# A change to a kernel

A Trainium2 kernel in Tile for eight cores. Each change is traced through the code before it is run; then its result is given, and at the end why.

## The reference

~~~python
import jax
import jax.numpy as jnp
from jax import lax
import numpy as np
D_MODEL = 2048
BATCH = 1
SEQ = 256
DEPTH = 1
GRID_W = 64
CTX_LEN = 256
HEAD_DIM = 128
N_Q_HEADS = 16
N_KV_HEADS = 4
Q_PER_KV = N_Q_HEADS // N_KV_HEADS
ATTN_WIDTH = N_Q_HEADS * HEAD_DIM
KV_WIDTH = N_KV_HEADS * HEAD_DIM
N_FOURIER_GROUPS = 4
FOURIER_GROUP_DIM = 256
FOURIER_WIDTH = N_FOURIER_GROUPS * FOURIER_GROUP_DIM
N_BRANCHES = 2
Q_END = ATTN_WIDTH
K_END = Q_END + KV_WIDTH
V_END = K_END + KV_WIDTH
F_END = V_END + FOURIER_WIDTH
IN_WIDTH = F_END + N_BRANCHES * D_MODEL
D_FF = 4 * D_MODEL
N_MOD = 6
Q_BLOCK = 128
ROPE_THETA = 10000.0
ROPE_AXIS_PAIRS = HEAD_DIM // 4
EPS = 1e-6
kernel_name = 'hybrid_gqa_fnet_adaln_prefix_block'
def rmsnorm(x, g):
    xf = x.astype(jnp.float32)
    xf = xf * lax.rsqrt(jnp.mean(xf * xf, axis=-1, keepdims=True) + EPS)
    return (xf * g.astype(jnp.float32)).astype(x.dtype)
def modulate(h, shift, scale):
    return h * (1 + scale) + shift
def axial_rope_tables(rows):
    inv = 1.0 / (ROPE_THETA ** (jnp.arange(ROPE_AXIS_PAIRS, dtype=jnp.float32) / ROPE_AXIS_PAIRS))
    row_ang = jnp.arange(rows, dtype=jnp.float32)[:, None] * inv
    col_ang = jnp.arange(GRID_W, dtype=jnp.float32)[:, None] * inv
    ang = jnp.concatenate([
        jnp.broadcast_to(row_ang[:, None, :], (rows, GRID_W, ROPE_AXIS_PAIRS)),
        jnp.broadcast_to(col_ang[None, :, :], (rows, GRID_W, ROPE_AXIS_PAIRS))], axis=-1)
    ang = ang.reshape(rows * GRID_W, 2 * ROPE_AXIS_PAIRS)
    return jnp.cos(ang), jnp.sin(ang)
def apply_rope(x, cos, sin):
    xf = x.astype(jnp.float32).reshape(x.shape[:-1] + (HEAD_DIM // 2, 2))
    x1, x2 = xf[..., 0], xf[..., 1]
    c = cos[None, :, None, :]
    s = sin[None, :, None, :]
    out = jnp.stack([x1 * c - x2 * s, x1 * s + x2 * c], axis=-1)
    return out.reshape(x.shape).astype(x.dtype)
def heads(t, n_heads):
    return t.reshape(t.shape[0], t.shape[1], n_heads, HEAD_DIM)
def block_attention(q, k, v):
    b, n = q.shape[0], q.shape[1]
    nblk = n // Q_BLOCK
    qb = q.reshape(b, nblk, Q_BLOCK, N_KV_HEADS, Q_PER_KV, HEAD_DIM).transpose(1, 0, 2, 3, 4, 5)
    scale = HEAD_DIM ** -0.5
    def one_block(q_blk):
        s = jnp.einsum('bqhgd,bkhd->bhgqk', q_blk, k).astype(jnp.float32) * scale
        p = jax.nn.softmax(s, axis=-1).astype(v.dtype)
        return jnp.einsum('bhgqk,bkhd->bqhgd', p, v)
    o = lax.map(one_block, qb)
    return o.transpose(1, 0, 2, 3, 4, 5).reshape(b, n, ATTN_WIDTH)
def fourier_mix(u):
    b, n = u.shape[0], u.shape[1]
    ug = u.astype(jnp.float32).reshape(b, n, N_FOURIER_GROUPS, FOURIER_GROUP_DIM)
    f = jnp.fft.fft2(ug, axes=(1, 3), norm='ortho').real
    return f.reshape(b, n, FOURIER_WIDTH).astype(u.dtype)
def merge_branches(attn_o, four_in, gate_logits, w_attn_o, w_fourier, w_out):
    a = attn_o @ w_attn_o
    f = fourier_mix(four_in) @ w_fourier
    g_a, g_f = jnp.split(gate_logits, N_BRANCHES, axis=-1)
    return (jax.nn.sigmoid(g_a) * a + jax.nn.sigmoid(g_f) * f) @ w_out
def sq_relu_mlp(h, w1, w2):
    return jnp.square(jax.nn.relu(h @ w1)) @ w2
def setup_float32(seed: int = 0) -> dict:
    key = jax.random.key(0)
    ks = jax.random.split(key, 17)
    def nrm(k, shape, scale):
        return jax.random.normal(k, shape, dtype=jnp.float32) * scale
    return {
        'x': nrm(ks[0], (BATCH, SEQ, D_MODEL), 1.0),
        'c': nrm(ks[1], (BATCH, D_MODEL), 1.0),
        'ctx': nrm(ks[2], (BATCH, CTX_LEN, D_MODEL), 1.0),
        'c_ctx': nrm(ks[3], (D_MODEL,), 1.0),
        'w_ada': nrm(ks[4], (DEPTH, D_MODEL, N_MOD * D_MODEL), 0.5 * D_MODEL ** -0.5),
        'b_ada': nrm(ks[5], (DEPTH, N_MOD * D_MODEL), 0.02),
        'norm1_g': 1.0 + nrm(ks[6], (DEPTH, D_MODEL), 0.02),
        'w_in': nrm(ks[7], (DEPTH, D_MODEL, IN_WIDTH), D_MODEL ** -0.5),
        'q_norm_g': 1.0 + nrm(ks[8], (DEPTH, HEAD_DIM), 0.02),
        'k_norm_g': 1.0 + nrm(ks[9], (DEPTH, HEAD_DIM), 0.02),
        'w_attn_o': nrm(ks[10], (DEPTH, ATTN_WIDTH, D_MODEL), ATTN_WIDTH ** -0.5),
        'w_fourier': nrm(ks[11], (DEPTH, FOURIER_WIDTH, D_MODEL), FOURIER_WIDTH ** -0.5),
        'w_out': nrm(ks[12], (DEPTH, D_MODEL, D_MODEL), D_MODEL ** -0.5),
        'norm2_g': 1.0 + nrm(ks[13], (DEPTH, D_MODEL), 0.02),
        'w1': nrm(ks[14], (DEPTH, D_MODEL, D_FF), D_MODEL ** -0.5),
        'w2': nrm(ks[15], (DEPTH, D_FF, D_MODEL), D_FF ** -0.5),
        'final_norm_g': 1.0 + nrm(ks[16], (D_MODEL,), 0.02),
    }
def reference_float32(x, c, ctx, c_ctx, w_ada, b_ada, norm1_g, w_in, q_norm_g, k_norm_g,
              w_attn_o, w_fourier, w_out, norm2_g, w1, w2, final_norm_g):
    n_lat = x.shape[1]
    ROWS = n_lat // GRID_W
    cos, sin = axial_rope_tables(ROWS)
    xc = ctx
    for l in range(DEPTH):
        need_ctx_out = l < DEPTH - 1
        w_in_l = w_in[l]
        mod = jax.nn.silu(c) @ w_ada[l] + b_ada[l]
        mod_c = jax.nn.silu(c_ctx) @ w_ada[l] + b_ada[l]
        sh1, sc1, g1, sh2, sc2, g2 = jnp.split(mod[:, None, :], N_MOD, axis=-1)
        csh1, csc1, cg1, csh2, csc2, cg2 = jnp.split(mod_c, N_MOD, axis=-1)
        h = modulate(rmsnorm(x, norm1_g[l]), sh1, sc1)
        hc = modulate(rmsnorm(xc, norm1_g[l]), csh1, csc1)
        p = h @ w_in_l
        q = apply_rope(rmsnorm(heads(p[..., :Q_END], N_Q_HEADS), q_norm_g[l]), cos, sin)
        k = apply_rope(rmsnorm(heads(p[..., Q_END:K_END], N_KV_HEADS), k_norm_g[l]), cos, sin)
        v = heads(p[..., K_END:V_END], N_KV_HEADS)
        kc = rmsnorm(heads(hc @ w_in_l[:, Q_END:K_END], N_KV_HEADS), k_norm_g[l])
        vc = heads(hc @ w_in_l[:, K_END:V_END], N_KV_HEADS)
        k_all = jnp.concatenate([k, kc], axis=1)
        v_all = jnp.concatenate([v, vc], axis=1)
        o = block_attention(q, k_all, v_all)
        y = merge_branches(o, p[..., V_END:F_END], p[..., F_END:], w_attn_o[l], w_fourier[l], w_out[l])
        if need_ctx_out:
            qc = rmsnorm(heads(hc @ w_in_l[:, :Q_END], N_Q_HEADS), q_norm_g[l])
            pcr = hc @ w_in_l[:, V_END:]
            oc = block_attention(qc, kc, vc)
            yc = merge_branches(oc, pcr[..., :FOURIER_WIDTH], pcr[..., FOURIER_WIDTH:],
                                w_attn_o[l], w_fourier[l], w_out[l])
            xc = xc + cg1 * yc
            hc2 = modulate(rmsnorm(xc, norm2_g[l]), csh2, csc2)
            xc = xc + cg2 * sq_relu_mlp(hc2, w1[l], w2[l])
        x = x + g1 * y
        h2 = modulate(rmsnorm(x, norm2_g[l]), sh2, sc2)
        x = x + g2 * sq_relu_mlp(h2, w1[l], w2[l])
    return rmsnorm(x, final_norm_g)
_drawn_inputs = setup_float32
def setup_float32(seed=0):
    import zlib
    import numpy as np
    out = dict(_drawn_inputs(seed))
    spreads = {}
    factors = {'ctx': 6.324,
     'norm1_g': 8.0,
     'q_norm_g': 8.0,
     'k_norm_g': 8.0,
     'norm2_g': 5.904,
     'final_norm_g': 2.914}
    for name, (base, spread) in spreads.items():
        noise = np.random.default_rng([zlib.crc32(name.encode()), seed]).standard_normal(out[name].shape)
        drawn = base * np.exp(spread * noise) if base else spread * noise
        out[name] = jnp.asarray(drawn.astype(out[name].dtype))
    for name, factor in factors.items():
        out[name] = (out[name] * factor).astype(out[name].dtype)
    return out
def setup_inputs():
    return {k: jnp.asarray(v).astype(jnp.bfloat16) for k, v in setup_float32(0).items()}
def reference(**inputs):
    out = reference_float32(**{k: v.astype(jnp.float32) for k, v in inputs.items()})
    return jax.tree.map(lambda v: v.astype(jnp.bfloat16), out)
~~~

## The kernel

This version passes the check below. Parts that the changes do not touch are left out, as marked.

~~~python
import numpy as np
import concourse.bass as bass
from concourse import mybir
from concourse.libnrt import PhysicalAddress, get_dma_mask_from_physical, logical_to_physical_core_id
AX = ("core_a", "core_b", "hbm")
BF = mybir.dt.bfloat16
F16 = mybir.dt.float16
F32 = mybir.dt.float32
ACTF = mybir.ActivationFunctionType
OP = mybir.AluOpType
EPS = 1e-6
def input_shard_spec():
    return {
        "x": (None, None, AX),
        "ctx": (None, None, AX),
        "norm1_g": (None, AX),
        "norm2_g": (None, AX),
        "final_norm_g": (AX,),
        "w_attn_o": (None, None, AX),
        "w_fourier": (None, None, AX),
        "w_out": (None, None, AX),
        "w1": (None, None, AX),
        "w2": (None, AX, None),
    }
def _tables():
    p = np.arange(128)
    ident = np.eye(128)
    perm = np.zeros((128, 128))
    for i in range(64):
        perm[2 * i + 1, 2 * i] = -1.0
        perm[2 * i, 2 * i + 1] = 1.0
    inv = 1.0 / (10000.0 ** (np.arange(32) / 32.0))
    t = np.arange(256)
    ang = np.concatenate([(t // 64)[:, None] * inv, (t % 64)[:, None] * inv], axis=1)
    cos = np.repeat(np.cos(ang), 2, axis=1).T
    sin = np.repeat(np.sin(ang), 2, axis=1).T
    th = 2.0 * np.pi * ((t[:, None] * t[None, :]) % 256) / 256.0
    C, S = np.cos(th) / 16.0, np.sin(th) / 16.0
    seq = np.concatenate([C, S], axis=1).reshape(2, 128, 512).transpose(1, 0, 2).reshape(128, 1024)
    ch = np.concatenate([C, -S], axis=1).reshape(2, 128, 512).transpose(1, 0, 2).reshape(128, 1024)
    a = np.concatenate([ident, perm], axis=1).astype(np.float16)
    ex = np.zeros((128, 2, 3))
    ex[:, 0] = [-0.5, 1.0, 0.0]
    ex[:, 1] = [0.0, 0.0, 1.0]
    through = np.concatenate([np.ones((128, 256)), np.zeros((128, 256))], axis=1)
    b = np.concatenate([cos, sin, cos, sin, through], axis=1).astype(np.float16)
    return a, ex.reshape(128, 6).astype(np.float32), b, seq.astype(np.float16), ch.astype(np.float16)
def _target(arm, r):
    ph = logical_to_physical_core_id(arm.logical - arm.logical % 8 + r, arm.node_id_4)
    pa = PhysicalAddress.from_phys(ph, node_id=arm.node_id_4)
    return dict(pid=pa.pnc, routing_id=pa.rid, dma_engine_mask=get_dma_mask_from_physical(int(arm) % 128, ph))
def kernel(tc, ins, outs):
    nc = tc.nc
    G = [list(range(8))]
    ET = mybir.EngineType
    SYNC = mybir.DependencyInfo(mybir.DependencyClass.Sync, mybir.DependencyReason.DATA)
    pid = nc.sync.partition_id()
    out = outs[0]
    ta, tex, tb, tseq, tch = [nc.inline_tensor(t, name=f"tab{i}") for i, t in enumerate(_tables())]
    def kt(ap):
        return ap.rearrange("(t p) c -> p t c", p=128)
    def after(inst, *others):
        for o in others:
            tc.add_manual_dep(inst.ins, o.ins.name, SYNC, reason="pace")
        return inst
    with (
        tc.sbuf_pool(name="sb", bufs=1) as sb,
        tc.sbuf_pool(name="wk", bufs=2) as wk,
        tc.psum_pool(name="ps", bufs=8) as psp,
        tc.manual_schedule(engines={ET.PE, ET.SP, ET.Pool, ET.DVE, ET.Activation}),
    ):
        eps_t = sb.tile([128, 1], F32, name="eps_t")
        nc.vector.memset(eps_t[:], EPS)
        one_t = sb.tile([128, 1], F32, name="one_t")
        nc.vector.memset(one_t[:], 1.0)
        ones = sb.tile([128, 128], BF, name="ones")
        nc.vector.memset(ones[:], 1.0 / 128)
        one8 = sb.tile([8, 128], BF, name="one8")
        nc.vector.memset(one8[:], 1.0)
        def power(dst, src, scale, ex, tmp, n=128):
            nc.scalar.activation(out=tmp, in_=src, func=ACTF.Ln, scale=scale, bias=eps_t[0:n])
            nc.scalar.activation(out=dst, in_=tmp, func=ACTF.Exp, scale=ex)
        def ps():
            return psp.tile([128, 512], F32, name="ps")
        mm = nc.tensor.matmul
        buf = lambda shape, dt, name, tag=None: sb.tile(shape, dt, name=name, **({"tag": tag} if tag else {}))
        xs = buf([128, 4, 256], BF, "xs")
        cst = buf([128, 256], F16, "cst")
        ident, perm = cst[:, 0:128], cst[:, 128:256]
# ... lines 90 to 102 left out
        col = pid * 256
        def load_ada1(s, h, *dep):
            after(nc.sync.dma_start(
                out=wada1[:, 8 * h:8 * h + 8, 256 * s:256 * s + 256],
                in_=kt(wada[1024 * h:1024 * h + 1024, s, bass.ds(col, 256)]),
            ), *dep)
# ... lines 109 to 114 left out
        par = pid % 2
# ... lines 116 to 127 left out
        h2_o = [buf([128, 256], BF, f"h2_o{j}") for j in range(2)]
        h2_a = [o_b[:, 2048 * j:2048 * j + 2048].bitcast(BF).rearrange("p (r f) -> p r f", r=8) for j in range(2)]
        sq2_o, sq2_a = buf([1, 256], BF, "sq2_o"), buf([8, 256], BF, "sq2_a")
        pt_v = [hx_a[:, 2048 * t:2048 * t + 2048].bitcast(BF).rearrange("p (r f) -> p r f", r=8) for t in range(2)]
        fin_o = buf([128, 2, 258], BF, "fin_o")
        nc.vector.memset(fin_o[:], 0.0)
        nc.vector.memset(hc_a[:, 4096:4128], 0.0)
        fin_v = hc_a[:].bitcast(BF).rearrange("p (t r f) -> p t r f", r=8, t=2)
        shared = [ssq_a, hx_a, hc_a, kv_a, fp_a, f_a, o_b, *m_a, sq2_a]
        with tc.collective(replica_groups=G, shared_outs=[t[:] for t in shared], sems=17) as cc:
            sems = list(cc.sems)
            ap = lambda t: t if isinstance(t, bass.AP) else t[:]
            def gather(dst, src, pat, how="repeat"):
                sem = sems.pop(0)
                dst, src = ap(dst), ap(src)
                inc = cc.remote_dma_broadcast_einops(dst, src, remote_sem=sem, **{how: pat})
                cc.wait_inc(sem, inc, acquire=[dst])
            def pair(moves):
                sem = sems.pop(0)
                n = 0
                for arm in tc.SwitchCoreId([ET.Pool]):
                    r = arm.logical % 8
                    xfers = []
                    for dst, own, mate in moves(r % 2):
                        for src, to, half in ((mate, r ^ 1, 0x00FF), (own, r, 0xFF00)):
                            t = _target(arm, to)
                            xfers.append(bass.RemoteDMATransfer(
                                src=src, dsts=[bass.Dst(dst, rid=t["routing_id"], pnc=t["pid"], write_sem=sem.sem)],
                                dma_engine_mask=t["dma_engine_mask"] & half))
                    n = 8 * len(xfers)
                    cc.remote_dma_fused(xfers)
                cc.wait_inc(sem, n, acquire=[m[0] for c in range(2) for m in moves(c)])
            sq4 = []
            for t in range(4):
                junk = wk.tile([128, 256], BF, name="junk", tag="h256")
                if t < 2:
                    sq4.append(nc.scalar.activation(out=junk[:], in_=xs[:, t, :], func=ACTF.Square, accum_out=ssq_o[:, t:t + 1]))
                else:
                    sq4.append(nc.vector.tensor_tensor_reduce(out=junk[:], in0=xs[:, t, :], in1=xs[:, t, :], op0=OP.mult, op1=OP.add,
                                                              scale=1.0, scalar=0.0, accum_out=ssq_o[:, t:t + 1]))
            load_ada1(1, 0, *sq4)
            load_ada1(1, 1)
            wq = buf([128, 16, 256], BF, "wq", "tB")
            nc.sync.dma_start(out=wq[:, 0:8, :], in_=kt(win[0:1024, bass.ds(col, 256)]))
            rope = buf([128, 512], F16, "rope")
            nc.sync.dma_start(out=rope[:], in_=tb[:, 0:512])
            ropekv = buf([128, 512], F16, "ropekv")
            nc.sync.dma_start(out=ropekv[:], in_=tb[:, bass.ds(par * 512 + 512, 512)])
            kvx = buf([128, 3], F32, "kvx")
            nc.sync.dma_start(out=kvx[:], in_=tex[:, bass.ds(par * 3, 3)])
            nc.sync.dma_start(out=rowsn[2:4], in_=r128(ins["norm2_g"][0]))
            nc.sync.dma_start(out=rowsn[4:6], in_=r128(ins["final_norm_g"]))
            nc.sync.dma_start(out=rowsn[6:7], in_=r128(ins["q_norm_g"][0]))
            nc.sync.dma_start(out=rowsn[7:8], in_=r128(ins["k_norm_g"][0]))
            gather(ssq_a, ssq_o, "R p f -> S p R f")
            rp = ps()
            mm(rp[:, 0:32], lhsT=rows[:], rhs=ident[0:32, 0:32], start=True, stop=True)
            vec = buf([128, 52], F32, "vec")
            nc.vector.tensor_copy(vec[:, 0:32], rp[:, 0:32])
            th = buf([128, 32], F32, "th")
            nc.scalar.activation(out=th[:], in_=vec[:, 0:32], func=ACTF.Exp, scale=-1.0)
            nc.vector.tensor_scalar(out=th[:], in0=th[:], scalar1=1.0, scalar2=None, op0=OP.add)
            nc.vector.reciprocal(out=th[:], in_=th[:])
# ... lines 191 to 199 left out
            mp = ps()
            def mod1_part(s, h):
                for i in (2 * s, 2 * s + 1):
                    for k in range(8 * h, 8 * h + 8):
                        mm(mp[:, 2 * i:2 * i + 2], lhsT=wada1[:, k, 128 * i:128 * i + 128], rhs=sil[:, k, :],
                           start=(i == 0 and k == 0), stop=(k == 15), skip_group_check=True)
# ... lines 206 to 236 left out
            for i in range(2):
                nc.vector.scalar_tensor_tensor(out=g1s[:, i, :], in0=mod1[:, 2:4, i], scalar=1.0, in1=n1g, op0=OP.add, op1=OP.mult)
            def modulated(s, ho, *dep):
                a = nc.vector.tensor_scalar(out=ho[:, 0, :], in0=xh[s][0][:, 0:256], scalar1=g1s[:, s, 0:1], scalar2=mod1[:, 0, s:s + 1],
                                            op0=OP.mult, op1=OP.add)
                b = nc.scalar.activation(out=ho[:, 1, :], in_=xh[s][1][:, 0:256], func=ACTF.Identity,
                                         scale=g1s[:, s, 1:2], bias=mod1[:, 1, s:s + 1])
                return [after(a, *dep), after(b, *dep)]
# ... lines 245 to 253 left out
            for _ in range(10):
                mm(warm[:], lhsT=ident, rhs=wq[:, 0:2, :].rearrange("p a b -> p (a b)"), start=True, stop=True)
            rp3 = ps()
            mm(rp3[:, 0:8], lhsT=rowsn[:], rhs=ident[0:8, 0:8], start=True, stop=True)
            nc.vector.tensor_copy(vec[:, 34:40], rp3[:, 2:8])
            cosg = buf([128, 2, 256], F16, "cosg")
            pmg = buf([128, 2, 128], F16, "pmg")
            kvg = buf([128, 1], F32, "kvg")
            nc.vector.scalar_tensor_tensor(out=kvg[:], in0=kg, scalar=kvx[:, 1:2], in1=kvx[:, 2:3], op0=OP.mult, op1=OP.add)
            tabs = ((qg, rope), (kvg[:], ropekv))
            for i, (g, tab) in enumerate(tabs):
                nc.vector.tensor_scalar(out=cosg[:, i, :], in0=tab[:, 0:256], scalar1=g, scalar2=None, op0=OP.mult)
                nc.vector.tensor_scalar(out=pmg[:, i, :], in0=perm, scalar1=g, scalar2=None, op0=OP.mult)
            def norm_sq(p, n):
                sq = wk.tile([128, 512], BF, name="sq", tag="h512", bufs=6)
                nc.scalar.activation(out=sq[:, 0:n], in_=p, func=ACTF.Square)
                return sq
            def norm_rs(sq, n, ex=-0.5):
                sp = ps()
                mm(sp[:, 0:n], lhsT=ones[:], rhs=sq[:, 0:n], start=True, stop=True)
                rs = wk.tile([128, 512], F32, name="rs", tag="f512")
                power(rs[:, 0:n], sp[:, 0:n], 1.0, ex, rs[:, 0:n])
                return rs
            def norm_qn(p, rs, n):
                qn = wk.tile([128, 512], F16, name="qn", tag="h512", bufs=6)
                nc.vector.tensor_tensor(out=qn[:, 0:n], in0=p, in1=rs[:, 0:n], op=OP.mult)
                return qn
            def norm_rope(qn, n, gi, dst):
                rp_ = ps()
                mm(rp_[:, 0:n], lhsT=pmg[:, gi, :], rhs=qn[:, 0:n], start=True, stop=True)
                t1 = wk.tile([128, 512], F16, name="t1", tag="h512", bufs=6)
                t2 = wk.tile([128, 512], F16, name="t2", tag="h512", bufs=6)
                for a in range(0, n, 256):
                    nc.vector.tensor_tensor(out=t1[:, a:a + 256], in0=qn[:, a:a + 256], in1=cosg[:, gi, :], op=OP.mult)
                    nc.vector.tensor_tensor(out=t2[:, a:a + 256], in0=rp_[:, a:a + 256], in1=tabs[gi][1][:, 256:512], op=OP.mult)
                nc.vector.tensor_tensor(out=dst, in0=t1[:, 0:n], in1=t2[:, 0:n], op=OP.add)
# ... lines 290 to 292 left out
            for h in range(2):
                for j in range(2):
                    for k in range(8 * h, 8 * h + 8):
                        qmm.append(mm(qp[:, 256 * j:256 * j + 256], lhsT=wq[:, k, 128 * j:128 * j + 128], rhs=hx(k),
                                   start=(k == 0 and j == 0), stop=(k == 15), skip_group_check=True))
            hcdone = modulated(1, hc_o, qmm[0])
            gather(hc_v, hc_o, "R p j f -> S p R j f")
            after(nc.sync.dma_start(out=wkvu[:, :, 128:256], in_=kt(win[:, bass.ds(pid * 128 + 3072, 128)])), *hcdone)
            dseq = buf([128, 2, 512], F16, "dseq")
            nc.sync.dma_start(out=dseq[:], in_=tseq[:, :].rearrange("p (a b) -> p a b", a=2))
            q_sq = norm_sq(qp[:], 512)
            def kv_proj(src):
                p = ps()
                for k in range(16):
                    mm(p[:, 0:256], lhsT=wkvu[:, k, 0:128], rhs=src(k), start=(k == 0), stop=(k == 15))
                return p
            kp = kv_proj(hx)
            k_sq = norm_sq(kp[:, 0:256], 256)
            q_rs = norm_rs(q_sq, 512)
            q_qn = norm_qn(qp[:], q_rs, 512)
            kcp = kv_proj(hc)
            k_rs = norm_rs(k_sq, 256, kvx[:, 0:1])
            kc_sq = norm_sq(kcp[:, 0:256], 256)
            k_qn = norm_qn(kp[:, 0:256], k_rs, 256)
            kc_rs = norm_rs(kc_sq, 256, kvx[:, 0:1])
            norm_rope(k_qn, 256, 1, kv_o[:, 0, :])
            kvdone = nc.vector.scalar_tensor_tensor(out=kv_o[:, 1, :], in0=kcp[:, 0:256], scalar=kvg[:], in1=kc_rs[:, 0:256],
                                                    op0=OP.mult, op1=OP.mult)
            pair(lambda c: [(kv_a[:, c, :, :], kv_o[:], kv_o[:])])
            kT = kv_a[:, 0, :, :].rearrange("p a b -> p (a b)")
            dch = buf([128, 512], F16, "dch")
            nc.sync.dma_start(out=dch[:], in_=tch[:, bass.ds(par * 512, 512)])
            wg = buf([128, 16, 512], BF, "wg", "tD")
            def load_wg(i, h, *dep):
                after(nc.sync.dma_start(out=wg[:, 8 * h:8 * h + 8, 256 * i:256 * i + 256],
                                        in_=kt(win[1024 * h:1024 * h + 1024, bass.ds(col + 4096 + 2048 * i, 256)])), *dep)
            load_wg(0, 0)
            load_wg(0, 1, kvdone)
            load_wg(1, 0)
            load_wg(1, 1)
            wf = buf([128, 8, 256], BF, "wf")
            nc.sync.dma_start(out=wf[:], in_=kt(ins["w_fourier"][0]))
            U = buf([128, 2, 128], F16, "U")
            up = ps()
            for t in range(2):
                for k in range(16):
                    mm(up[:, 128 * t:128 * t + 128], lhsT=hx(k)[:, 128 * t:128 * t + 128], rhs=wkvu[:, k, 128:256],
                       start=(k == 0), stop=(k == 15))
            norm_rope(q_qn, 512, 0, qT[:].rearrange("p a b -> p (a b)"))
            nc.scalar.copy(out=U[:].rearrange("p a b -> p (a b)"), in_=up[:, 0:256])
            abp = ps()
            for t in range(2):
                mm(abp[:], lhsT=U[:, t, :], rhs=dseq[:, t, :], start=(t == 0), stop=(t == 1))
            ab = buf([128, 512], F16, "ab")
            nc.scalar.copy(out=ab[:], in_=abp[:])
            V = buf([128, 4, 128], F16, "V")
            gt = buf([128, 2, 512], F32, "gt")
            gps = [None, None]
            def gate_part(i, h):
                if h == 0:
                    gps[i] = ps()
                for j in range(2):
                    for k in range(8 * h, 8 * h + 8):
                        mm(gps[i][:, 256 * j:256 * j + 256], lhsT=wg[:, k, 256 * i + 128 * j:256 * i + 128 * j + 128], rhs=hx(k),
                           start=(h == 0 and j == 0 and k == 0), stop=(k == 15), skip_group_check=True)
            def sigmoid(i):
                ge = gt[:, i, :]
                nc.vector.tensor_scalar(out=ge, in0=gps[i][:], scalar1=-80.0, scalar2=None, op0=OP.max)
                nc.scalar.activation(out=ge, in_=ge, func=ACTF.Exp, scale=-1.0)
                nc.scalar.activation(out=ge, in_=ge, func=ACTF.Ln, bias=one_t[:])
                nc.scalar.activation(out=ge, in_=ge, func=ACTF.Exp, scale=-1.0)
            sc = 128.0 ** -0.5
            P, mx, dgs, sps, tps = {}, {}, {}, {}, {}
            PT = [wk.tile([128, 4, 256], F16, name="PT") for _ in range(2)]
# ... lines 367 to 378 left out
            for i in range(4):
                mx[i] = wk.tile([128, 4], F32, name="mx", tag="mx", bufs=4)
                nc.vector.reduce_max(out=mx[i][:, 0:1], in_=sps[i][:], axis=mybir.AxisListType.X)
                nc.vector.tensor_scalar(out=mx[i][:, 1:2], in0=mx[i][:, 0:1], scalar1=-sc, scalar2=None, op0=OP.mult)
                P[i] = wk.tile([128, 512], F16, name="P", tag="P", bufs=4)
# ... lines 384 to 390 left out
            for i in range(4):
                nc.vector.reciprocal(out=mx[i][:, 3:4], in_=mx[i][:, 2:3])
                dgs[i] = wk.tile([128, 128], F16, name="dgs", tag="dgs", bufs=4)
# ... lines 394 to 414 left out
            wada2 = {}
            def load_ada(s, *dep):
                wada2[s] = buf([128, 16, 256], BF, f"wada2_{s}", f"tada{4 if s == 5 else s}")
                for h in range(2):
                    load_ada_half(s, h, *(dep if h == 0 else ()))
            def load_ada_half(s, h, *dep):
                after(nc.sync.dma_start(out=wada2[s][:, 8 * h:8 * h + 8, :], in_=kt(wada[1024 * h:1024 * h + 1024, s, bass.ds(col, 256)])), *dep)
            load_ada(2)
# ... lines 423 to 431 left out
            w1 = lambda k, n: w1t[k % 2, k // 8][:, (k // 2) % 4, 128 * n:128 * n + 128]
            w1src = ins["w1"][0].rearrange("(r j p) c -> p j r c", j=2, p=128)
            def load_w1(j, h, *dep):
                if (j, h) == (0, 0):
                    w1t[0, 0] = buf([128, 4, 1024], BF, "w1a")[:]
                elif (j, h) == (0, 1):
                    t = buf([128, 8, 1024], BF, "w1b", "tD")
                    w1t[0, 1], w1t[1, 0] = t[:, 0:4, :], t[:, 4:8, :]
                elif (j, h) == (1, 1):
                    w1t[1, 1] = buf([128, 4, 1024], BF, "w1d", "tada2")[:]
                load_w1c(j, h, 0, *dep)
                if (j, h) != (0, 0):
                    load_w1c(j, h, 1)
            def load_w1c(j, h, c, *dep):
                after(nc.sync.dma_start(out=w1t[j, h][:, 2 * c:2 * c + 2, :], in_=w1src[:, j, 4 * h + 2 * c:4 * h + 2 * c + 2, :]), *dep)
            mf = wk.tile([128, 512], F32, name="mf", tag="f512")
            nc.vector.tensor_tensor(out=mf[:], in0=gt[:, 1, :], in1=pf[:], op=OP.mult)
            pa = [ps() for _ in range(2)]
            for hd in range(2):
# ... lines 451 to 454 left out
            for j in range(2):
                ma = wk.tile([128, 256], F32, name="ma", tag="f256", bufs=3)
                nc.vector.tensor_tensor(out=ma[:], in0=gt[:, 0, 256 * j:256 * j + 256], in1=pa[j][:, 0:256], op=OP.mult)
                mdone = nc.vector.tensor_tensor(out=m_o[j][:], in0=ma[:], in1=mf[:, 256 * j:256 * j + 256], op=OP.add)
                gather(m_a[j], m_o[j], "R p f -> S p R f")
            load_ada(4, mdone)
            wada2[3] = buf([128, 16, 256], BF, "wada2_3", "tada3")
            load_ada_half(3, 0)
            mod2 = buf([128, 6, 2], F32, "mod2")
            def mod_part(s):
                p = ps()
                for j in range(2):
                    for k in range(16):
                        mm(p[:, j:j + 1], lhsT=wada2[s][:, k, 128 * j:128 * j + 128], rhs=sil[:, k, 0:1],
                           start=(k == 0), stop=(k == 15))
                nc.vector.tensor_tensor(out=mod2[:, s, :], in0=p[:, 0:2], in1=b_v[:, s, :], op=OP.add)
            mod_part(2)
            x1 = buf([128, 2, 256], F32, "x1")
            yp = [ps() for _ in range(2)]
            for h in range(2):
# ... lines 475 to 479 left out
            for j in range(2):
                nc.vector.scalar_tensor_tensor(out=x1[:, j, :], in0=yp[j][:, 0:256], scalar=mod2[:, 2, j:j + 1], in1=xT[:, j, :],
                                               op0=OP.mult, op1=OP.add)
                s2.append(wk.tile([128, 256], BF, name="s2", tag="h256"))
                s2done = nc.scalar.activation(out=s2[j][:], in_=x1[:, j, :], func=ACTF.Square)
            load_ada_half(3, 1, s2done)
            load_w1(0, 0)
            sqp = ps()
            for j in range(2):
                mm(sqp[0:1, 0:256], lhsT=ones[:, 0:1], rhs=s2[j][:], start=(j == 0), stop=(j == 1))
            nc.scalar.copy(out=sq2_o[:], in_=sqp[0:1, 0:256])
            gather(sq2_a, sq2_o, "R p f -> S (R p) f")
            mod_part(4)
            g2s = buf([128, 2], F32, "g2s")
            nc.vector.scalar_tensor_tensor(out=g2s[:], in0=mod2[:, 4, :], scalar=1.0, in1=n2g, op0=OP.add, op1=OP.mult)
            stp = ps()
            mm(stp[:, 0:256], lhsT=one8[:], rhs=sq2_a[:], start=True, stop=True)
            rv = wk.tile([128, 256], F32, name="rv", tag="f256", bufs=3)
            power(rv[:], stp[:, 0:256], 1.0 / 16, -0.5, rv[:])
            hg = [wk.tile([128, 256], F32, name="hg", tag="f256", bufs=3) for _ in range(2)]
            for j in range(2):
                nc.vector.scalar_tensor_tensor(out=hg[j][:], in0=x1[:, j, :], scalar=g2s[:, j:j + 1], in1=rv[:], op0=OP.mult, op1=OP.mult)
            mod_part(3)
            for j in range(2):
                h2done = nc.vector.tensor_scalar(out=h2_o[j][:], in0=hg[j][:], scalar1=mod2[:, 3, j:j + 1], scalar2=None, op0=OP.add)
                gather(h2_a[j], h2_o[j], "R p f -> S p R f")
            load_w1c(0, 0, 1, h2done)
            load_w1(0, 1)
            load_w1(1, 0)
            load_w1(1, 1)
            w2t = [buf([128, 8, 512], BF, "w2b", "tB")[:], buf([128, 8, 512], BF, "w2c", "tC")[:]]
            w2A = buf([128, 16, 512], BF, "w2a", "tA")
            w2t += [w2A[:, 0:8], w2A[:, 8:16]]
            w2 = lambda k, d: w2t[d // 512][:, k, d % 512:d % 512 + 128]
            for c in range(4):
                nc.sync.dma_start(out=w2t[c], in_=kt(ins["w2"][0, :, 512 * c:512 * c + 512]))
            load_ada(5)
            zp = [ps() for _ in range(4)]
            z = lambda n: zp[n // 2][:, 256 * (n % 2):256 * (n % 2) + 256]
            for c in range(4):
                for n in range(8):
                    for R in (2 * c, 2 * c + 1):
                        mm(z(n), lhsT=w1(2 * R, n), rhs=h2_a[0][:, R, :],
                           start=(R == 0 and n % 2 == 0), stop=False, skip_group_check=True)
            act = buf([128, 8, 256], BF, "act")
            for n in range(8):
                for R in range(8):
                    mm(z(n), lhsT=w1(2 * R + 1, n), rhs=h2_a[1][:, R, :], start=False, stop=(R == 7), skip_group_check=True)
                if n % 2:
                    q = n // 2
                    zr = wk.tile([128, 512], F32, name="zr", tag="f512")
                    nc.scalar.activation(out=zr[:], in_=zp[q][:], func=ACTF.Relu)
                    nc.vector.tensor_tensor(out=act[:, 2 * q:2 * q + 2, :].rearrange("p a b -> p (a b)"), in0=zr[:], in1=zr[:], op=OP.mult)
            fgd = buf([128, 2, 128], BF, "fgd")
            for j in range(2):
                nc.vector.tensor_scalar(out=fgd[:, j, :], in0=ident, scalar1=fg[:, j:j + 1], scalar2=None, op0=OP.mult)
            pt_o = [buf([128, 8, 256], BF, f"pt_o{t}", "tE" if t else "tada3") for t in range(2)]
            ot = [buf([128, 8, 256], BF, f"ot{t}", "tF" if t else "tada2") for t in range(2)]
            tok = lambda t: slice(128 * t, 128 * t + 128)
            def product(t, S):
                p = ps()
                for j in range(2):
                    for k in range(8):
                        mm(p[:, 128 * j:128 * j + 128], lhsT=w2(k, 256 * S + 128 * j), rhs=act[:, k, tok(t)], start=(k == 0), stop=(k == 7))
                (nc.scalar.copy if S % 2 else nc.vector.tensor_copy)(out=pt_o[t][:, S, :], in_=p[:, 0:256])
            x2, fsq = {}, {}
            def reduce(t):
                p = ps()
                for j in range(2):
                    for R in range(8):
                        mm(p[:, 128 * j:128 * j + 128], lhsT=ident, rhs=pt_v[t][:, R, 128 * j:128 * j + 128], start=(R == 0), stop=(R == 7))
                x2[t] = wk.tile([128, 2, 128], BF, name="x2", tag="h256")
                for j in range(2):
                    nc.vector.scalar_tensor_tensor(out=x2[t][:, j, :], in0=p[:, 128 * j:128 * j + 128], scalar=mod2[:, 5, j:j + 1], in1=x1[:, j, tok(t)],
                                                   op0=OP.mult, op1=OP.add)
                fsq[t] = wk.tile([128, 2, 128], BF, name="fsq", tag="fsq")
                nc.scalar.activation(out=fsq[t][:], in_=x2[t][:], func=ACTF.Square)
            def send_final(t):
                fp = ps()
                for j in range(2):
                    mm(fp[:, 128 * j:128 * j + 128], lhsT=x2[t][:, j, :], rhs=fgd[:, j, :], start=True, stop=True)
                sp = ps()
                for j in range(2):
                    mm(sp[:, 0:1], lhsT=fsq[t][:, j, :], rhs=ones[:, 0:1], start=(j == 0), stop=(j == 1))
                nc.vector.tensor_copy(fin_o[:, t, 0:256], fp[:, 0:256])
                nc.scalar.copy(out=fin_o[:, t, 256:257], in_=sp[:, 0:1])
                sem = sems.pop(0)
                for arm in tc.SwitchCoreId([ET.Pool]):
                    r = arm.logical % 8
                    to = _target(arm, 0)
                    assert to["dma_engine_mask"].bit_count() == (16 if r < 4 else 8)
                    cc.remote_dma(fin_v[:, t, r, :], fin_o[:, t, :], remote_sem=sem, **to)
                    if r == 0:
                        cc.wait_inc(sem, 96, acquire=[fin_v[:, t, :, :]])
            def store(t):
                fs = wk.tile([128, 1], F32, name="fs", tag="fs")
                nc.vector.tensor_reduce(out=fs[:], in_=fin_v[:, t, :, 256], axis=mybir.AxisListType.X, op=OP.add)
                nc.vector.tensor_scalar(out=fs[:], in0=fs[:], scalar1=0.0, scalar2=None, op0=OP.max)
                power(fs[:], fs[:], 1.0 / 16, -0.5, fs[:])
                nc.vector.tensor_scalar(out=ot[t][:], in0=fin_v[:, t, :, 0:256], scalar1=fs[:], scalar2=None, op0=OP.mult)
                nc.sync.dma_start(out=out[0, tok(t), :], in_=ot[t][:].rearrange("p r f -> p (r f)"))
            for S in range(8):
                product(0, S)
            gather(pt_v[0], pt_o[0], "R p S f -> S p R f", how="rearrange")
            for S in range(8):
                product(1, S)
                if S == 3:
                    mod_part(5)
                    reduce(0)
                if S == 5:
                    send_final(0)
            gather(pt_v[1], pt_o[1], "R p S f -> S p R f", how="rearrange")
            store(0)
            reduce(1)
            send_final(1)
            store(1)
~~~

## The check

Each version is built for the chip and then run in the instruction-level simulator with its race detector on. The run must end, and the outputs must be finite and agree with the reference within bounds. A version can fail by a data race, a semaphore race, a deadlock, NaN or inf, wrong values, a read of memory that it has not written, or a refusal by the build. The simulator fills memory that was never written with NaN and refuses most reads of bytes that still belong to an earlier tile. Tile gives a tile its slot at its first write; tiles of one tag take their slots in the order in which the code first writes them, while other ready work may be reordered; a deadlock over slots is found when the kernel is built.

## Change 1, to the kernel above

~~~diff
--- before.py
+++ after.py
@@ -36,15 +36,13 @@
     sin = np.repeat(np.sin(ang), 2, axis=1).T
     th = 2.0 * np.pi * ((t[:, None] * t[None, :]) % 256) / 256.0
     C, S = np.cos(th) / 16.0, np.sin(th) / 16.0
-    seq = np.concatenate([C, S], axis=1).reshape(2, 128, 512).transpose(1, 0, 2).reshape(128, 1024)
-    ch = np.concatenate([C, -S], axis=1).reshape(2, 128, 512).transpose(1, 0, 2).reshape(128, 1024)
+    seq = np.concatenate([C, S], axis=1)[0:128]
     a = np.concatenate([ident, perm], axis=1).astype(np.float16)
-    ex = np.zeros((128, 2, 3))
-    ex[:, 0] = [-0.5, 1.0, 0.0]
-    ex[:, 1] = [0.0, 0.0, 1.0]
-    through = np.concatenate([np.ones((128, 256)), np.zeros((128, 256))], axis=1)
-    b = np.concatenate([cos, sin, cos, sin, through], axis=1).astype(np.float16)
-    return a, ex.reshape(128, 6).astype(np.float32), b, seq.astype(np.float16), ch.astype(np.float16)
+    ex = np.zeros((128, 2, 4))
+    ex[:, 0] = [-0.5, 1.0, 0.0, 1.0]
+    ex[:, 1] = [0.0, 0.0, 1.0, -1.0]
+    b = np.concatenate([cos, sin], axis=1).astype(np.float16)
+    return a, ex.reshape(128, 8).astype(np.float32), b, seq.astype(np.float16)
 def _target(arm, r):
     ph = logical_to_physical_core_id(arm.logical - arm.logical % 8 + r, arm.node_id_4)
     pa = PhysicalAddress.from_phys(ph, node_id=arm.node_id_4)
@@ -56,7 +54,7 @@
     SYNC = mybir.DependencyInfo(mybir.DependencyClass.Sync, mybir.DependencyReason.DATA)
     pid = nc.sync.partition_id()
     out = outs[0]
-    ta, tex, tb, tseq, tch = [nc.inline_tensor(t, name=f"tab{i}") for i, t in enumerate(_tables())]
+    ta, tex, tb, tseq = [nc.inline_tensor(t, name=f"tab{i}") for i, t in enumerate(_tables())]
     def kt(ap):
         return ap.rearrange("(t p) c -> p t c", p=128)
     def after(inst, *others):
@@ -170,11 +168,9 @@
             wq = buf([128, 16, 256], BF, "wq", "tB")
             nc.sync.dma_start(out=wq[:, 0:8, :], in_=kt(win[0:1024, bass.ds(col, 256)]))
             rope = buf([128, 512], F16, "rope")
-            nc.sync.dma_start(out=rope[:], in_=tb[:, 0:512])
-            ropekv = buf([128, 512], F16, "ropekv")
-            nc.sync.dma_start(out=ropekv[:], in_=tb[:, bass.ds(par * 512 + 512, 512)])
-            kvx = buf([128, 3], F32, "kvx")
-            nc.sync.dma_start(out=kvx[:], in_=tex[:, bass.ds(par * 3, 3)])
+            nc.sync.dma_start(out=rope[:], in_=tb[:, :])
+            kvx = buf([128, 4], F32, "kvx")
+            nc.sync.dma_start(out=kvx[:], in_=tex[:, bass.ds(par * 4, 4)])
             nc.sync.dma_start(out=rowsn[2:4], in_=r128(ins["norm2_g"][0]))
             nc.sync.dma_start(out=rowsn[4:6], in_=r128(ins["final_norm_g"]))
             nc.sync.dma_start(out=rowsn[6:7], in_=r128(ins["q_norm_g"][0]))
@@ -260,6 +256,9 @@
             pmg = buf([128, 2, 128], F16, "pmg")
             kvg = buf([128, 1], F32, "kvg")
             nc.vector.scalar_tensor_tensor(out=kvg[:], in0=kg, scalar=kvx[:, 1:2], in1=kvx[:, 2:3], op0=OP.mult, op1=OP.add)
+            ropekv = buf([128, 512], F16, "ropekv")
+            nc.vector.tensor_scalar(out=ropekv[:, 0:256], in0=rope[:, 0:256], scalar1=kvx[:, 1:2], scalar2=kvx[:, 2:3], op0=OP.mult, op1=OP.add)
+            nc.vector.tensor_scalar(out=ropekv[:, 256:512], in0=rope[:, 256:512], scalar1=kvx[:, 1:2], scalar2=None, op0=OP.mult)
             tabs = ((qg, rope), (kvg[:], ropekv))
             for i, (g, tab) in enumerate(tabs):
                 nc.vector.tensor_scalar(out=cosg[:, i, :], in0=tab[:, 0:256], scalar1=g, scalar2=None, op0=OP.mult)
@@ -299,7 +298,7 @@
             gather(hc_v, hc_o, "R p j f -> S p R j f")
             after(nc.sync.dma_start(out=wkvu[:, :, 128:256], in_=kt(win[:, bass.ds(pid * 128 + 3072, 128)])), *hcdone)
             dseq = buf([128, 2, 512], F16, "dseq")
-            nc.sync.dma_start(out=dseq[:], in_=tseq[:, :].rearrange("p (a b) -> p a b", a=2))
+            nc.sync.dma_start(out=dseq[:, 0, :], in_=tseq[:, :])
             q_sq = norm_sq(qp[:], 512)
             def kv_proj(src):
                 p = ps()
@@ -320,8 +319,6 @@
                                                     op0=OP.mult, op1=OP.mult)
             pair(lambda c: [(kv_a[:, c, :, :], kv_o[:], kv_o[:])])
             kT = kv_a[:, 0, :, :].rearrange("p a b -> p (a b)")
-            dch = buf([128, 512], F16, "dch")
-            nc.sync.dma_start(out=dch[:], in_=tch[:, bass.ds(par * 512, 512)])
             wg = buf([128, 16, 512], BF, "wg", "tD")
             def load_wg(i, h, *dep):
                 after(nc.sync.dma_start(out=wg[:, 8 * h:8 * h + 8, 256 * i:256 * i + 256],
@@ -338,6 +335,13 @@
                 for k in range(16):
                     mm(up[:, 128 * t:128 * t + 128], lhsT=hx(k)[:, 128 * t:128 * t + 128], rhs=wkvu[:, k, 128:256],
                        start=(k == 0), stop=(k == 15))
+            nc.vector.tensor_copy(dseq[:, 1, 0:512:2], dseq[:, 0, 0:512:2])
+            nc.vector.tensor_scalar(out=dseq[:, 1, 1:512:2], in0=dseq[:, 0, 1:512:2], scalar1=-1.0, scalar2=None, op0=OP.mult)
+            dch = buf([128, 512], F16, "dch")
+            for a, sg in ((0, 1.0), (256, -1.0)):
+                nc.vector.tensor_scalar(out=dch[:, a:a + 256:2], in0=dseq[:, 0, a:a + 256:2], scalar1=sg, scalar2=None, op0=OP.mult)
+                nc.vector.tensor_scalar(out=dch[:, a + 1:a + 256:2], in0=dseq[:, 0, a + 1:a + 256:2], scalar1=kvx[:, 3:4], scalar2=sg,
+                                        op0=OP.mult, op1=OP.mult)
             norm_rope(q_qn, 512, 0, qT[:].rearrange("p a b -> p (a b)"))
             nc.scalar.copy(out=U[:].rearrange("p a b -> p (a b)"), in_=up[:, 0:256])
             abp = ps()
@@ -440,8 +444,7 @@
                 elif (j, h) == (1, 1):
                     w1t[1, 1] = buf([128, 4, 1024], BF, "w1d", "tada2")[:]
                 load_w1c(j, h, 0, *dep)
-                if (j, h) != (0, 0):
-                    load_w1c(j, h, 1)
+                load_w1c(j, h, 1)
             def load_w1c(j, h, c, *dep):
                 after(nc.sync.dma_start(out=w1t[j, h][:, 2 * c:2 * c + 2, :], in_=w1src[:, j, 4 * h + 2 * c:4 * h + 2 * c + 2, :]), *dep)
             mf = wk.tile([128, 512], F32, name="mf", tag="f512")
@@ -460,6 +463,7 @@
             load_ada(4, mdone)
             wada2[3] = buf([128, 16, 256], BF, "wada2_3", "tada3")
             load_ada_half(3, 0)
+            load_ada_half(3, 1)
             mod2 = buf([128, 6, 2], F32, "mod2")
             def mod_part(s):
                 p = ps()
@@ -482,7 +486,6 @@
                                                op0=OP.mult, op1=OP.add)
                 s2.append(wk.tile([128, 256], BF, name="s2", tag="h256"))
                 s2done = nc.scalar.activation(out=s2[j][:], in_=x1[:, j, :], func=ACTF.Square)
-            load_ada_half(3, 1, s2done)
             load_w1(0, 0)
             sqp = ps()
             for j in range(2):
@@ -496,15 +499,13 @@
             mm(stp[:, 0:256], lhsT=one8[:], rhs=sq2_a[:], start=True, stop=True)
             rv = wk.tile([128, 256], F32, name="rv", tag="f256", bufs=3)
             power(rv[:], stp[:, 0:256], 1.0 / 16, -0.5, rv[:])
-            hg = [wk.tile([128, 256], F32, name="hg", tag="f256", bufs=3) for _ in range(2)]
-            for j in range(2):
-                nc.vector.scalar_tensor_tensor(out=hg[j][:], in0=x1[:, j, :], scalar=g2s[:, j:j + 1], in1=rv[:], op0=OP.mult, op1=OP.mult)
             mod_part(3)
             for j in range(2):
-                h2done = nc.vector.tensor_scalar(out=h2_o[j][:], in0=hg[j][:], scalar1=mod2[:, 3, j:j + 1], scalar2=None, op0=OP.add)
+                hg = wk.tile([128, 256], F32, name="hg", tag="f256", bufs=3)
+                nc.vector.scalar_tensor_tensor(out=hg[:], in0=x1[:, j, :], scalar=g2s[:, j:j + 1], in1=rv[:], op0=OP.mult, op1=OP.mult)
+                h2done = nc.vector.tensor_scalar(out=h2_o[j][:], in0=hg[:], scalar1=mod2[:, 3, j:j + 1], scalar2=None, op0=OP.add)
                 gather(h2_a[j], h2_o[j], "R p f -> S p R f")
-            load_w1c(0, 0, 1, h2done)
-            load_w1(0, 1)
+            load_w1(0, 1, h2done)
             load_w1(1, 0)
             load_w1(1, 1)
             w2t = [buf([128, 8, 512], BF, "w2b", "tB")[:], buf([128, 8, 512], BF, "w2c", "tC")[:]]
@@ -523,7 +524,10 @@
                            start=(R == 0 and n % 2 == 0), stop=False, skip_group_check=True)
             act = buf([128, 8, 256], BF, "act")
             for n in range(8):
-                for R in range(8):
+                for R in range(4):
+                    mm(z(n), lhsT=w1(2 * R + 1, n), rhs=h2_a[1][:, R, :], start=False, stop=False, skip_group_check=True)
+            for n in range(8):
+                for R in range(4, 8):
                     mm(z(n), lhsT=w1(2 * R + 1, n), rhs=h2_a[1][:, R, :], start=False, stop=(R == 7), skip_group_check=True)
                 if n % 2:
                     q = n // 2
@@ -533,6 +537,15 @@
             fgd = buf([128, 2, 128], BF, "fgd")
             for j in range(2):
                 nc.vector.tensor_scalar(out=fgd[:, j, :], in0=ident, scalar1=fg[:, j:j + 1], scalar2=None, op0=OP.mult)
+            fgrow = buf([128, 256], F32, "fgrow")
+            fgp = ps()
+            for j in range(2):
+                mm(fgp[:, 128 * j:128 * j + 128], lhsT=ones[:], rhs=fgd[:, j, :], start=True, stop=True)
+            nc.vector.tensor_scalar(out=fgrow[:], in0=fgp[:, 0:256], scalar1=128.0, scalar2=None, op0=OP.mult)
+            x1h = buf([128, 2, 256], F16, "x1h")
+            nc.vector.tensor_copy(x1h[:], x1[:])
+            nc.vector.memset(fin_v[:, :, :, 256:258], 0.0)
+            g2d = buf([128, 2, 128], F16, "g2d")
             pt_o = [buf([128, 8, 256], BF, f"pt_o{t}", "tE" if t else "tada3") for t in range(2)]
             ot = [buf([128, 8, 256], BF, f"ot{t}", "tF" if t else "tada2") for t in range(2)]
             tok = lambda t: slice(128 * t, 128 * t + 128)
@@ -542,27 +555,16 @@
                     for k in range(8):
                         mm(p[:, 128 * j:128 * j + 128], lhsT=w2(k, 256 * S + 128 * j), rhs=act[:, k, tok(t)], start=(k == 0), stop=(k == 7))
                 (nc.scalar.copy if S % 2 else nc.vector.tensor_copy)(out=pt_o[t][:, S, :], in_=p[:, 0:256])
-            x2, fsq = {}, {}
-            def reduce(t):
+            def finish(t):
                 p = ps()
                 for j in range(2):
+                    c = slice(128 * j, 128 * j + 128)
+                    mm(p[:, c], lhsT=x1h[:, j, tok(t)], rhs=ident, start=True, stop=False)
                     for R in range(8):
-                        mm(p[:, 128 * j:128 * j + 128], lhsT=ident, rhs=pt_v[t][:, R, 128 * j:128 * j + 128], start=(R == 0), stop=(R == 7))
-                x2[t] = wk.tile([128, 2, 128], BF, name="x2", tag="h256")
-                for j in range(2):
-                    nc.vector.scalar_tensor_tensor(out=x2[t][:, j, :], in0=p[:, 128 * j:128 * j + 128], scalar=mod2[:, 5, j:j + 1], in1=x1[:, j, tok(t)],
-                                                   op0=OP.mult, op1=OP.add)
-                fsq[t] = wk.tile([128, 2, 128], BF, name="fsq", tag="fsq")
-                nc.scalar.activation(out=fsq[t][:], in_=x2[t][:], func=ACTF.Square)
-            def send_final(t):
-                fp = ps()
-                for j in range(2):
-                    mm(fp[:, 128 * j:128 * j + 128], lhsT=x2[t][:, j, :], rhs=fgd[:, j, :], start=True, stop=True)
-                sp = ps()
-                for j in range(2):
-                    mm(sp[:, 0:1], lhsT=fsq[t][:, j, :], rhs=ones[:, 0:1], start=(j == 0), stop=(j == 1))
-                nc.vector.tensor_copy(fin_o[:, t, 0:256], fp[:, 0:256])
-                nc.scalar.copy(out=fin_o[:, t, 256:257], in_=sp[:, 0:1])
+                        mm(p[:, c], lhsT=pt_v[t][:, R, c], rhs=g2d[:, j, :], start=False, stop=(R == 7))
+                nc.vector.tensor_tensor(out=fin_o[:, t, 0:256], in0=p[:, 0:256], in1=fgrow[:], op=OP.mult)
+                junk = wk.tile([128, 256], BF, name="junk2", tag="h256")
+                nc.scalar.activation(out=junk[:], in_=p[:, 0:256], func=ACTF.Square, accum_out=fin_o[:, t, 256:258].bitcast(F32))
                 sem = sems.pop(0)
                 for arm in tc.SwitchCoreId([ET.Pool]):
                     r = arm.logical % 8
@@ -573,23 +575,24 @@
                         cc.wait_inc(sem, 96, acquire=[fin_v[:, t, :, :]])
             def store(t):
                 fs = wk.tile([128, 1], F32, name="fs", tag="fs")
-                nc.vector.tensor_reduce(out=fs[:], in_=fin_v[:, t, :, 256], axis=mybir.AxisListType.X, op=OP.add)
-                nc.vector.tensor_scalar(out=fs[:], in0=fs[:], scalar1=0.0, scalar2=None, op0=OP.max)
-                power(fs[:], fs[:], 1.0 / 16, -0.5, fs[:])
-                nc.vector.tensor_scalar(out=ot[t][:], in0=fin_v[:, t, :, 0:256], scalar1=fs[:], scalar2=None, op0=OP.mult)
-                nc.sync.dma_start(out=out[0, tok(t), :], in_=ot[t][:].rearrange("p r f -> p (r f)"))
+                nc.vector.tensor_reduce(out=fs[:], in_=fin_v[:, t, :, 256:258].bitcast(F32).rearrange("p r f -> p (r f)"), axis=mybir.AxisListType.X, op=OP.add)
+                power(fs[:], fs[:], 1.0 / 2048, -0.5, fs[:])
+                for h in range(2):
+                    nc.vector.tensor_scalar(out=ot[t][:, 4 * h:4 * h + 4, :], in0=fin_v[:, t, 4 * h:4 * h + 4, 0:256], scalar1=fs[:], scalar2=None, op0=OP.mult)
+                    (nc.scalar if h else nc.sync).dma_start(out=out[0, tok(t), 1024 * h:1024 * h + 1024],
+                                                            in_=ot[t][:, 4 * h:4 * h + 4, :].rearrange("p r f -> p (r f)"))
             for S in range(8):
                 product(0, S)
             gather(pt_v[0], pt_o[0], "R p S f -> S p R f", how="rearrange")
             for S in range(8):
                 product(1, S)
+                if S == 2:
+                    mod_part(5)
+                    for j in range(2):
+                        nc.vector.tensor_scalar(out=g2d[:, j, :], in0=ident, scalar1=mod2[:, 5, j:j + 1], scalar2=None, op0=OP.mult)
                 if S == 3:
-                    mod_part(5)
-                    reduce(0)
-                if S == 5:
-                    send_final(0)
+                    finish(0)
             gather(pt_v[1], pt_o[1], "R p S f -> S p R f", how="rearrange")
             store(0)
-            reduce(1)
-            send_final(1)
+            finish(1)
             store(1)
~~~

### Trace

1. Hunks in order.
- `_tables`: `seq` cut to [128, 512], `ch` and `through` removed, `ex` widened to [128, 8], `b` cut to [128, 512].
- Four inline tensors; `kvx` is [128, 4]; `rope` loads all of `tb`.
- `ropekv` and `dch` are now computed on VectorE; `dseq[:, 1, :]` is derived from `dseq[:, 0, :]`.
- `load_w1(0, 0)` loads both chunks; `load_ada_half(3, 1)` moves up; `hg` is allocated per j; the `h2done` pace moves to `load_w1(0, 1)`.
- The second MLP pass is split into R 0..3 and R 4..7.
- New `fgrow`, `x1h`, `g2d`, PSUM tile `fgp`, and a memset of `fin_v[..., 256:258]`.
- `finish` replaces `reduce` and `send_final`; `store` uses an F32 sum and two DMAs.

2. Are the derived sequence rows right? Row t+128 has angle θ + πu, so both cos and sin gain (-1)^u. Columns 0..255 hold C and 256..511 hold S; 256 is even, so column parity equals u parity. The copy covers `0:512:2` and the -1 multiply `1:512:2`: 256 columns each, all of row block 1. Negating fp16 is exact.

3. Is `dch` right? The old row block was `[C, -S]` for rows 128·par + p. Now a=0 uses sg=1 and a=256 uses sg=-1. Even columns get sg; odd columns get `kvx[:, 3:4]`·sg, with `kvx` entry 3 equal to 1 for par 0 and -1 for par 1. `a + 1:a + 256:2` is 128 columns. Both values match. The readers of `dch` are in lines left out; its four writes stand before the `abp` products and before those lines.

4. `ropekv`: for par 0 entries 1, 2 are 1, 0, giving cos and sin. For par 1 they are 0, 1, giving 1 and 0, the old `through`. `kvx[:, 0:1]` is still -0.5 or 0. The write precedes the `cosg` loop on the same engine, and the sine half is first read in `norm_rope`, later still. Tile tracks that read after write.

5. Loads under `manual_schedule`. `wada2[3]` gets its slot at half 0, and half 1 follows in the same tile before `mod_part(3)`. `load_w1(0, 1, h2done)` makes SP wait for h2. Does h2 need something behind it on SP? It needs wada2 3 and 4, both queued earlier. No cycle. The four chunk pairs (0,0), (0,1), (1,0), (1,1) are all still loaded.

6. `hg`, tag f256 with bufs=3: ma, ma, rv, hg, hg. rv needs one slot and each hg one, released by its `tensor_scalar`. That fits.

7. MLP groups. In each of the four zp banks the only start is at n even, R=0, in the first pass. The odd n finds its bits clear and overwrites, then adds. The split passes use `start=False` throughout, R 0..3 then 4..7, with stop at R=7. For n=1 the Relu on zp[0] follows the last write to that bank; PE then works in zp[1].

8. `fgp`: ones hold 1/128 and `fgd` is diagonal, so every partition receives fg/128 and the scale 128.0 restores fg exactly. The second start clears bits in the same bank, but the j=0 columns are already finished, and the Trainium skill's PSUM page says the data stay. VectorE writes `fgrow` before `finish` reads it.

9. `finish` geometry. `product` leaves [channel, token] in `pt_o`. With `lhsT=pt_v[t][:, R, c]` and `rhs=g2d[:, j, :]`, out is [token, channel] with the gate applied per channel. `lhsT=x1h[:, j, tok(t)]`, `rhs=ident` gives x1 transposed in the same bank and columns. start is on the x1 product, then eight additions; the j=1 start comes after j=0's stop. fp16 with bf16 operands already occurred in `reduce` (ident against `pt_v`). `g2d` is written at S=2, after `mod_part(5)`, and read at S=3.

10. Both `tensor_tensor` (VectorE) and `activation` (ScalarE) read p in one bank. Could they collide? Reads by two engines collide too, but Tile serializes any same-bank pair of engines within a tensor. VectorE has one PSUM input and `fgrow` in SBUF, which is legal.

11. Scaling. Previously ones supplied 1/128 and power 1/16; now a raw sum times 1/2048. Equal. Squares are taken before fg, as before. x1 in fp16 and the gate in fp16 cost about 2^-11 relative, below the bf16 output rounding.

12. F32 views. `fin_o[:, t, 256:258]` starts at byte 516t + 512, that is 512 or 1028, both multiples of 4. In `fin_v` a row is 516 bytes and a t block 4128 bytes, so all eight sums are aligned, with step 129 fp32. The reduce reads eight values. How the builder's `rearrange` merges (r f) with f=1 is not visible; nothing printed refuses it.

13. The removed max with 0: on cores 1..7 `fin_v` holds stale hc, whose bits as fp32 could be negative and make Ln NaN. The new memset zeroes columns 256:258 of all 16 rows, so there the sum is 0 and fs is near 1000, finite. Columns 0:256 hold old hc bytes, written by the hc gather and the early tail memset, so nothing is unwritten.

14. Can that memset on core 0 race with a remote write of `fin_v`? A remote core sends `fin_o` only after `finish(0)`, which needs `pt_v[0]` from all cores, core 0 included. Core 0's `pt_o[0]` even S copies are VectorE instructions behind the memset, and VectorE is strict FIFO, so the gather's wait on the S=6 copy covers the memset. The chain closes through the gather's `cc.wait_inc`. Reads of hc by `kv_proj` are tracked locally, and every core's hc had arrived before them.

15. Semaphores: `finish` pops one each, where `send_final` did; the order stays pt 0, final 0, pt 1, final 1. The count 96 and the transfer size are unchanged.

16. `store`: halves r 0..3 and 4..7 give 1024 columns each, covering 2048. The ScalarE DMA waits for VectorE's second half, which needs every core's `finish(0)`; that stands before `store(0)` on every core, so no cycle forms.

17. Space: fgrow 1024, x1h 1024, g2d 512, kvx 4 bytes added; fsq's two 512-byte slots go. Net about 1.5 KiB; the total cannot be formed from the printed lines.

18. No fault stands. The riskiest access is the `fin_v` memset on core 0 against remote writes, closed by the `gather(pt_v[0], pt_o[0], ...)` that depends on later VectorE copies. The residual doubt is the builder's handling of the strided F32 view and the space. The forecast is a pass.

Verdict before the run: it passes the check (chance of passing: 80 in 100).

### Result

The version produced NaN or inf.

~~~text
concourse.bass_interp.WorkerFailure: Worker process crashed during simulation: 5 (exit code 1), 7 (exit code 1)
Worker 5 raised bass_rust.NonfiniteError: fin_o_154 has 2 nan elements, 0.006056201550387597%
(The other workers' errors are in this exception's `raised`, and on stderr.)
~~~

## Trying a fix

Workers 5 and 7 crashed; only worker 5's message is printed: 2 NaN in `fin_o_154`. Two elements at 0.006056 % make 33024, which is 128 × 258, one bf16 block `fin_o[:, t, :]` as `cc.remote_dma` reads it. The change's `accum_out=fin_o[:, t, 256:258].bitcast(F32)` puts each fp32 sum of squares into two bf16 columns. The low mantissa half is arbitrary and, read as bf16, is NaN when its bits 14 to 7 are all ones and a lower bit is set: about one word in 256, so about 0.5 of 128. The sum itself can be finite. A repair has to send only finite bf16 numbers. Sending everything as F32 would hide NaN in even bf16 columns, so the sum is split instead into a bf16 value and its bf16 remainder, and `store` adds both.

~~~diff
--- before.py
+++ after.py
@@ -565,5 +565,9 @@
                 nc.vector.tensor_tensor(out=fin_o[:, t, 0:256], in0=p[:, 0:256], in1=fgrow[:], op=OP.mult)
                 junk = wk.tile([128, 256], BF, name="junk2", tag="h256")
-                nc.scalar.activation(out=junk[:], in_=p[:, 0:256], func=ACTF.Square, accum_out=fin_o[:, t, 256:258].bitcast(F32))
+                fsum = wk.tile([128, 1], F32, name="fsum", tag="fsum")
+                nc.scalar.activation(out=junk[:], in_=p[:, 0:256], func=ACTF.Square, accum_out=fsum[:])
+                nc.vector.tensor_copy(fin_o[:, t, 256:257], fsum[:])
+                nc.vector.scalar_tensor_tensor(out=fin_o[:, t, 257:258], in0=fin_o[:, t, 256:257], scalar=-1.0, in1=fsum[:],
+                                               op0=OP.mult, op1=OP.add)
                 sem = sems.pop(0)
                 for arm in tc.SwitchCoreId([ET.Pool]):
@@ -575,9 +579,11 @@
                         cc.wait_inc(sem, 96, acquire=[fin_v[:, t, :, :]])
             def store(t):
-                fs = wk.tile([128, 1], F32, name="fs", tag="fs")
-                nc.vector.tensor_reduce(out=fs[:], in_=fin_v[:, t, :, 256:258].bitcast(F32).rearrange("p r f -> p (r f)"), axis=mybir.AxisListType.X, op=OP.add)
-                power(fs[:], fs[:], 1.0 / 2048, -0.5, fs[:])
+                fs = wk.tile([128, 2], F32, name="fs", tag="fs")
+                for c in range(2):
+                    nc.vector.tensor_reduce(out=fs[:, c:c + 1], in_=fin_v[:, t, :, 256 + c], axis=mybir.AxisListType.X, op=OP.add)
+                nc.vector.tensor_tensor(out=fs[:, 0:1], in0=fs[:, 0:1], in1=fs[:, 1:2], op=OP.add)
+                power(fs[:, 0:1], fs[:, 0:1], 1.0 / 2048, -0.5, fs[:, 0:1])
                 for h in range(2):
-                    nc.vector.tensor_scalar(out=ot[t][:, 4 * h:4 * h + 4, :], in0=fin_v[:, t, 4 * h:4 * h + 4, 0:256], scalar1=fs[:], scalar2=None, op0=OP.mult)
+                    nc.vector.tensor_scalar(out=ot[t][:, 4 * h:4 * h + 4, :], in0=fin_v[:, t, 4 * h:4 * h + 4, 0:256], scalar1=fs[:, 0:1], scalar2=None, op0=OP.mult)
                     (nc.scalar if h else nc.sync).dma_start(out=out[0, tok(t), 1024 * h:1024 * h + 1024],
                                                             in_=ot[t][:, 4 * h:4 * h + 4, :].rearrange("p r f -> p (r f)"))
~~~

Both tail columns now hold true bf16 numbers, so a finite sum gives finite payload, and value plus remainder keeps about sixteen bits of it. The transfer size, the count 96 and the semaphores stay. On cores 1 to 7 the memset still makes both sums 0. The new tag costs a few bytes. Risk remains in what the early stop hid: the `fin_v` memset against remote writes, and accuracy. Chance of passing: 85 in 100.

The patched version passed the check.

The pass confirms that finite bf16 columns remove the NaN and that the `fin_v` memset and the accuracy hold; it does not isolate the remainder column, and the patched version was not run on a chip. The patch removes the patterns that the check refused and adds no ordering. It only quiets the check: a plain copy would carry the old bytes unchanged, so it mends nothing that a chip would meet. It gives up the raw fp32 sum for a value and a remainder, with more VectorE instructions. The try's "has to send only finite bf16 numbers" is too strict: sending the two tail columns by themselves under an F32 view would also read the sum in its own type (not run). The message names no access, but its 33024 elements are the slice `fin_o[:, t, :]`, which in the printed code only `cc.remote_dma` reads.

## Why change 1 failed

The simulator judges finiteness in the type by which an access reads the bytes, whatever the type of the write. The rule comes from the message and its arithmetic. Before the change `nc.scalar.copy` wrote a rounded bf16 sum to column 256, and column 257 kept the zero of the first memset.

On a chip only the checker objects: the send has bf16 on both sides, a plain copy, and the reader bitcasts back to F32 (not run).

The trace in hindsight. Step 12 missed the fault, though what it states holds. It took "F32 views" and tested only alignment and step, "that is 512 or 1028, both multiples of 4", then worried about `rearrange`. It did not ask whether every access to those bytes uses the F32 view. The printed send does not. With 128 sums per slice, two slices and eight cores there are 2048 low halves; at roughly one in 258, if the bits are uniform, about eight would be NaN patterns, so a failure was to be expected.

Step 13 considered bit patterns, but only stale hc bytes seen as fp32 and never the reverse view. Step 15 looked at the transfer and checked just its size and count. Step 18 then named the strided F32 view only as a builder doubt; its "No fault stands" was false. Step 16 says of every core that the second half needs every core's `finish(0)`; that holds only on core 0, where `cc.wait_inc` stands in the arm `r == 0`, and no cycle forms either way. The `fin_v` memset that it called the riskiest access stayed in the patched version, which passed. Recounted, the byte offsets and the roughly 1.5 KiB of net growth hold.

To carry over. When a change stores fp32 through a bitcast inside a bf16 tile, check every access that still reads those bytes as bf16, a DMA included. This simulator's finiteness check can see NaN in the low half of a finite sum.
